# A change to a kernel

A Trainium2 kernel in Tile. Each change is traced through the code before it is run; then its result is given, and at the end why.

## The inputs

From the reference program:

~~~python
D_MODEL = 1024
BATCH = 1
SEQ = 256
DEPTH = 1
N_META = 16
BLOCK = 128
D_FF = 2816
EPS = 1e-6
NEG_INF = -1e30
MLA_HEADS = 8
MLA_Q_RANK = 256
MLA_KV_RANK = 128
MLA_NOPE_DIM = 64
MLA_ROPE_DIM = 32
MLA_QK_DIM = MLA_NOPE_DIM + MLA_ROPE_DIM
MLA_V_DIM = 64
ROPE_THETA = 10000.0
FOX_HEADS = 8
FOX_HEAD_DIM = 64
D_MIX = MLA_HEADS * MLA_V_DIM + FOX_HEADS * FOX_HEAD_DIM
IN_SPLITS = (MLA_Q_RANK, MLA_KV_RANK, MLA_ROPE_DIM, 3 * FOX_HEADS * FOX_HEAD_DIM, FOX_HEADS)
D_IN = sum(IN_SPLITS)
HG_HEADS = 8
HG_DK = 128
HG_DV = D_MODEL // HG_HEADS
HG_KW = HG_HEADS * HG_DK
HG_VW = HG_HEADS * HG_DV
HG_CHUNK = 32
CONV_WIDTH = D_MODEL
CONV_K = 31
IN_SIZES = (HG_KW, HG_KW, HG_VW, HG_VW, CONV_WIDTH, CONV_WIDTH, D_MODEL, D_MODEL)
IN_SPLITS_2 = tuple(int(s) for s in np.cumsum(IN_SIZES)[:-1])
N_IN = sum(IN_SIZES)
PEER_HEADS = 8
PEER_NKEYS = 128
PEER_EXPERTS = PEER_NKEYS * PEER_NKEYS
PEER_DQ = 256
PEER_TOPK = 16
PEER_BLOCK = 128
_drawn_inputs = setup_inputs
def setup_inputs(seed=0):
    out = dict(first_inputs(seed))
    for name, value in second_inputs(seed + 1).items():
        if name != "x":
            out[name + "_2"] = value
    return out
def setup_inputs(seed=0):
    import zlib
    import numpy as np
    out = dict(_drawn_inputs(seed))
    spreads = {}
    factors = {'g_ffn1': 5.328,
     'g_mix': 5.182,
     'g_cq': 8.0,
     'g_ckv': 8.0,
     'g_q_mla': 8.0,
     'g_k_mla': 8.0,
     'g_q_fox': 8.0,
     'g_k_fox': 8.0,
     'g_ffn2': 6.301,
     'ada_b_2': 3.912,
     'norm1_g_2': 8.0,
     'hg_norm_g_2': 45.881,
     'conv_b_2': 64.0,
     'conv_ln_g_2': 64.0,
     'conv_ln_b_2': 64.0,
     'norm2_g_2': 59.456,
     'final_g_2': 7.932}
    for name, (base, spread) in spreads.items():
        noise = np.random.default_rng([zlib.crc32(name.encode()), seed]).standard_normal(out[name].shape)
        drawn = base * np.exp(spread * noise) if base else spread * noise
        out[name] = jnp.asarray(drawn.astype(out[name].dtype))
    for name, factor in factors.items():
        out[name] = (out[name] * factor).astype(out[name].dtype)
    return out
~~~

## The kernel

This version passes the check below. Parts that the changes do not touch are left out, as marked.

~~~python
import math
from contextlib import ExitStack, contextmanager
import numpy as np
import concourse.bass as bass
import concourse.tile as tile
from concourse import mybir
from concourse._compat import with_exitstack
F32 = mybir.dt.float32
F32R = mybir.dt.float32r
BF16 = mybir.dt.bfloat16
U32 = mybir.dt.uint32
AF = mybir.ActivationFunctionType
ALU = mybir.AluOpType
AX = mybir.AxisListType
PSUM = bass.MemoryType.PSUM
EPS = 1e-6
NEG = -1e30
NM = 16
S = 256
T1 = NM + S
KC = 8
NF = 22
NH = 8
KEYS = 128
TOPK = 16
POOL_TAPS = 5
COLS = [
    ("g_ffn1", 8), ("g_mix", 8), ("g_ffn2", 8), ("norm1_g", 8), ("norm2_g", 8), ("hg_g", 8),
    ("conv_b", 8), ("ln_g", 8), ("ln_b", 8), ("final_g", 8), ("lb0", 8), ("lb1", 8), ("c", 8),
    ("ada_b", 48), ("g_cq", 2), ("g_ckv", 1), ("gq", 1), ("gk", 1), ("gks", 1), ("gqf", 1), ("gkf", 1),
    ("b_f", 1), ("conv_w", 248),
]
COL = {}
_o = 0
for _n, _w in COLS:
    COL[_n] = (_o, _w)
    _o += _w
NCOL = _o
@with_exitstack
def two_blocks(ctx: ExitStack, tc: tile.TileContext, A, out):
    nc = tc.nc
    act, vec, pool, pe = nc.scalar, nc.vector, nc.gpsimd, nc.tensor
    const = ctx.enter_context(tc.tile_pool(name="const", bufs=1))
    cols = const.tile([128, NCOL], F32, name="cols")
    nc.sync.dma_start(out=cols, in_=A["cols"])
    ident = const.tile([128, 128], F32, name="ident")
    ones = const.tile([128, 128], F32, name="ones")
    vec.memset(ones, 1.0)
    eps = const.tile([128, 1], F32, name="eps")
    vec.memset(eps, EPS)
    def col(name, k=0, p0=0, p1=128):
        o = COL[name][0] + k
        return cols[p0:p1, o:o + 1]
    xp = ctx.enter_context(tc.tile_pool(name="x", bufs=1))
    dram = ctx.enter_context(tc.tile_pool(name="hd", bufs=1, space=bass.MemoryType.DRAM))
    hs = ExitStack()
    hp = hs.enter_context(tc.tile_pool(name="h", bufs=1, side="right"))
    stages = ExitStack()
    sm = hs.enter_context(tc.tile_pool(name="sm", bufs=2, side="right"))
    wp = ctx.enter_context(tc.tile_pool(name="w", bufs=3))
    wx = stages.enter_context(tc.tile_pool(name="wx", bufs=1))
    streamed = [0]
    banks = []
    @contextmanager
    def psum(**tags):
        with tc.tile_pool(name="ps", bufs=1, space=PSUM) as p:
            banks.append((p, tags))
            yield
            banks.pop()
    def bank(name):
        p, tags = banks[-1]
        t = p.tile([128, 512], F32, name=name, tag=name, bufs=tags[name])
        return t
    def weights(ap, n=1024, e=None, parts=1, four=True):
        p = wx if four and streamed[0] % 4 == 3 else wp
        streamed[0] += 1
        raw = p.tile([128, 1024], F32, name="wraw")
        hi = p.tile([128, 1024], F32R, name="whi")
        lo = p.tile([128, 1024], F32R, name="wlo")
        for i in range(parts):
            c = slice(i * n // parts, (i + 1) * n // parts)
            nc.sync.dma_start(out=raw[:, c], in_=ap[:, c])
            act.copy(hi[:, c], raw[:, c])
            (e or vec).tensor_sub(lo[:, c], raw[:, c], hi[:, c])
        return hi, lo
    def mm3(o, wh, wl, xh, xl, first, last):
        pe.matmul(o, lhsT=wh, rhs=xh, start=first, stop=False)
        pe.matmul(o, lhsT=wh, rhs=xl, start=False, stop=False)
        pe.matmul(o, lhsT=wl, rhs=xh, start=False, stop=last)
    def project(o, w, xs, n=KC, t0=0, t1=None):
        hi, lo = w
        for k in range(n):
            c = slice(k * 128, (k + 1) * 128)
            xh, xl = xs[k]
            mm3(o, hi[:, c], lo[:, c], xh[:, t0:t1], xl[:, t0:t1], k == 0, k == n - 1)
    def rstd_of(o, ssum, n):
        act.activation(o, ssum, AF.Sqrt, bias=eps[:o.shape[0]], scale=1.0 / n)
        vec.reciprocal(o, o)
    def rstd_full(p, acc, n, T, name, b="sum"):
        s = bank(b)
        tc.keep_in_program_order(pe.matmul(s[:, :T], lhsT=ones, rhs=acc, start=True, stop=True))
        r = p.tile([128, T], F32, name=name, bufs=1)
        rstd_of(r, s[:, :T], n)
        return r
    def sum_squares(p, xs, T, e=None):
        e = e or pool
        acc = p.tile([128, T], F32, name="ss_acc", bufs=1)
        for k, x in enumerate(xs):
            sq = acc if k == 0 else p.tile([128, T], F32, name="ss_sq", bufs=2)
            if e is pool:
                pool.tensor_mul(sq, x, x)
            else:
                act.activation(sq, x, AF.Square)
            if k:
                e.tensor_add(acc, acc, sq)
        return acc
    def split_scaled(p, xs, gains, T, nm="x"):
        res = []
        for k, x in enumerate(xs):
            hi = p.tile([128, T1], F32R, name=f"{nm}h{k}", bufs=1)
            lo = p.tile([128, T1], F32R, name=f"{nm}l{k}", bufs=1)
            act.activation(hi[:, :T], x, AF.Copy, scale=gains[k])
            vec.scalar_tensor_tensor(lo[:, :T], x, gains[k], hi[:, :T], op0=ALU.mult, op1=ALU.subtract)
            res.append((hi, lo))
        return res
    def split(p, x, T, nm, bufs=1):
        hi = p.tile([x.shape[0], T], F32R, name=nm + "h", bufs=bufs)
        lo = p.tile([x.shape[0], T], F32R, name=nm + "l", bufs=bufs)
        act.copy(hi, x)
        vec.tensor_sub(lo, x, hi)
        return hi, lo
    rows = hp.tile([8, 12, 128], F32R, name="rows")
    first = weights(A["w1_gu"][0], parts=2)
    h = []
    for k in range(KC):
        t = hp.tile([128, T1], F32, name=f"h{k}")
        nc.sync.dma_start(out=t, in_=A["x"][k])
        h.append(t)
    nc.sync.dma_start(out=ident, in_=A["ident"])
    def ffn(xs, T, gname, wgu, wd, g0, g1, wg=None):
        with tc.tile_pool(name="ffn", bufs=2) as p, psum(mm=6, sum=1, ada=1):
# ... lines 142 to 146 left out
            def gate_up(f):
                res = []
                for e2 in range(2):
                    w = wg if wg and 2 * f + e2 == 0 else weights(wgu[2 * f + e2])
                    o = bank("mm")
                    project(o[:, :T], w, x3, t1=T)
                    res.append(o)
                return res
            ahead = [gate_up(0), gate_up(1)]
            r = rstd_full(sm, ss, 1024, T, "rstd")
            if wg:
                raw = p.tile([8, 12, 128], F32, name="raw", bufs=1)
                nc.sync.dma_start(out=raw, in_=A["rows"])
                pool.tensor_copy(rows, raw)
            for f in range(NF):
                pg, pu = ahead.pop(0)
                g = p.tile([128, T], F32, name="g")
                vec.tensor_mul(g, pg[:, :T], r)
                act.activation(g, g, AF.Silu)
                if f + 2 < NF:
                    ahead.append(gate_up(f + 2))
                u = p.tile([128, T], F32, name="u")
                vec.tensor_mul(u, pu[:, :T], r)
                vec.tensor_mul(u, u, g)
                a3.append(split(p, u, T, f"a{f}"))
                if f % 7 < rate:
                    next(side)
            tc.keep_in_program_order(act.activation(dry, eps, AF.Sqrt))
            for d in range(KC):
                for _ in range(2):
                    next(side, None)
                o = bank("mm")
                for n, (c0, nk) in enumerate(((0, 8), (8, 8), (16, 6))):
                    hi, lo = weights(wd[d, :, c0 * 128:(c0 + nk) * 128], nk * 128)
# ... lines 181 to 185 left out
    def mixer():
        es = ExitStack()
        p = es.enter_context(tc.tile_pool(name="mix", bufs=1))
        pw = es.enter_context(tc.tile_pool(name="mixw", bufs=2))
        es.enter_context(psum(mm=2, sum=1, sc=2, pt=1, pm=1, po=1))
        rope = p.tile([128, 2, T1], F32, name="rope")
        nc.sync.dma_start(out=rope, in_=A["rope"])
        masks = p.tile([128, 128 + NM + T1], F32, name="masks")
        nc.sync.dma_start(out=masks, in_=A["masks"])
        sel = p.tile([128, 12, 8], F32, name="sel")
        nc.sync.dma_start(out=sel, in_=A["sel"])
        es.enter_context(tc.manual_schedule(engines={mybir.EngineType.PE}))
        x3 = split_scaled(xp, h, [col("g_mix", k) for k in range(KC)], T1)
        ss = sum_squares(sm, h, T1)
        def win(i, t0, n, b="mm", ks=range(KC), o=None, w=None):
            o = o or bank(b)
            hi, lo = w or weights(A["w_in"][i], e=vec if i < 4 else pool)
            for k in ks:
                c = slice(k * 128, (k + 1) * 128)
                mm3(o[:, :n], hi[:, c], lo[:, c], x3[k][0][:, t0:t0 + n], x3[k][1][:, t0:t0 + n], k == 0, k == KC - 1)
            return o
        def by_token(src, name):
            o = bank("sum")
            for i in range(2):
                pe.transpose(o[:, 8 * i:8 * i + 8], src[:, i * 128:(i + 1) * 128], ident[:8, :8])
            t = p.tile([128, 2, 8], F32, name=name)
            vec.tensor_copy(t, o[:, :16].rearrange("p (a b) -> p a b", a=2))
            return t
        def head_rstd(o, n, T, name):
            q = p.tile([8, T1], F32, name=name)
            rstd_of(q[:, :T], o[:8, :T], n)
            return q[:, :T]
        eps2 = p.tile([128, 1], F32, name="eps2")
        vec.memset(eps2, EPS * EPS)
        guard = p.tile([128, 8], F32, name="guard")
# ... lines 221 to 224 left out
        rx = r[:, NM:]
        cqo.append(win(1, NM, S))
        ckvo = win(2, 0, T1, "sc")
        misc = win(3, 0, T1, "sc")
        for c in range(2):
            t = p.tile([128, S], F32, name=f"cq{c}")
            vec.tensor_mul(t, cqo[c][:, :S], rx)
            cq.append(t)
            hi, lo = (p.tile([128, S], F32R, name=f"cq{c}{n}") for n in "hl")
            act.activation(hi, t, AF.Copy, scale=col("g_cq", c))
            vec.scalar_tensor_tensor(lo, t, col("g_cq", c), hi, op0=ALU.mult, op1=ALU.subtract)
            cq3.append((hi, lo))
        ckv = p.tile([128, T1], F32, name="ckv")
        vec.tensor_mul(ckv, ckvo[:, :T1], r)
        sq_cq = sum_squares(pw, cq, S, vec)
        sq_ckv = pw.tile([128, T1], F32, name="ksq", bufs=3)
        act.activation(sq_ckv, ckv, AF.Square)
        kpe = p.tile([128, T1], F32, name="kpe")
        vec.tensor_mul(kpe[64:96], misc[64:96, :T1], r[64:96])
        kps = p.tile([128, T1], F32, name="kps")
        vec.tensor_mul(kps[64:96], misc[32:64, :T1], r[32:64])
        fl = p.tile([8, T1], F32, name="fl")
        vec.tensor_mul(fl, misc[0:8, :T1], r[0:8])
        FK, FQ, FV = [], [], [p.tile([128, 512], F32, name=f"FV{i}") for i in range(3)]
        fsq = {}
        def fox(dst, i, t0, T, nm):
            c = len(dst)
            o = bank("mm")
            w = weights(A["w_in"][i], e=pool)
            win(i, t0, T, ks=range(4), o=o, w=w)
            yield
            win(i, t0, T, ks=range(4, 8), o=o, w=w)
            dst.append(p.tile([128, T], F32, name=f"{nm}{c}"))
            vec.tensor_mul(dst[c], o[:, :T], r[:, t0:])
            t = p.tile([128, T1], F32, name=f"sq{c}")
            act.activation(t[:, :T], dst[c], AF.Square)
            fsq[nm, c] = t
            yield
        def foxes():
            for c in range(4):
                yield from fox(FK, 4 + c, 0, T1, "fk")
            for c in range(4):
                yield from fox(FQ, 8 + c, NM, S, "fq")
        parts = foxes()
        def step(n):
            for _ in range(n):
                next(parts)
        def sum_fox(nm, T):
            o = bank("sum")
            for c in range(4):
                pe.matmul(o[:8, :T], lhsT=sel[:, 8 + c], rhs=fsq[nm, c][:, :T], start=c == 0, stop=c == 3)
            return o
        step(1)
        rk_ = rstd_full(pw, sq_ckv, 128, T1, "rstd_ckv", "po")
        vec.scalar_tensor_tensor(ckv, ckv, col("g_ckv"), rk_, op0=ALU.mult, op1=ALU.mult)
        ckh, ckl = split(p, ckv, T1, "ckv")
        rot = p.tile([128, T1], F32, name="rot")
        vec.scalar_tensor_tensor(rot[64:96], kpe[64:96], col("gk", 0, 64, 96), rope[64:96, 0], op0=ALU.mult, op1=ALU.mult)
        vec.scalar_tensor_tensor(kps[64:96], kps[64:96], col("gks", 0, 64, 96), rope[64:96, 1], op0=ALU.mult, op1=ALU.mult)
        vec.tensor_add(rot[64:96], rot[64:96], kps[64:96])
        kpq = p.tile([128, T1], F32, name="kpq")
        pool.memset(kpq, 0.0)
        pool.tensor_mul(kpq[64:96], kpe[64:96], kpe[64:96])
        step(4)
        K = [p.tile([96, T1], F32, name=f"K{q}") for q in range(NH)]
        wkv = weights(A["w_ukv"], e=pool)
        ksq = []
        for c in range(4):
            o = bank("mm" if c % 2 else "sc")
            cs = slice(c * 128, (c + 1) * 128)
            mm3(o[:, :T1], wkv[0][:, cs], wkv[1][:, cs], ckh, ckl, True, True)
            t = pw.tile([128, T1], F32, name="ksq", bufs=3)
            act.activation(t, o[:, :T1], AF.Square)
            ksq.append(t)
            act.activation(K[2 * c][0:64], o[0:64, :T1], AF.Copy, scale=col("gk", 0, 0, 64))
            vec.tensor_scalar(K[2 * c + 1][0:64], o[64:128, :T1], col("gk", 0, 0, 64), None, op0=ALU.mult)
            if c == 1:
                ksum = bank("pt")
                pe.matmul(ksum[:8, :T1], lhsT=ones[:, :8], rhs=kpq, start=True, stop=False)
            if c == 2:
                for n in range(2):
                    pe.matmul(ksum[:8, :T1], lhsT=sel[:, 8 + n], rhs=ksq[n], start=False, stop=False)
        V = []
        for i, t0 in enumerate((NM, NM + 128, 0)):
            o = bank("mm" if i == 1 else "sc")
            mm3(o, ckh[:, t0:t0 + 128], ckl[:, t0:t0 + 128], wkv[0][:, 512:], wkv[1][:, 512:], True, True)
            t = p.tile([128, 512], F32, name=f"V{i}")
            if i < 2:
                act.copy(t, o)
            else:
                pool.memset(t, 0.0)
                act.copy(t[:NM], o[:NM])
            V.append(t)
        for n in range(2, 4):
            pe.matmul(ksum[:8, :T1], lhsT=sel[:, 8 + n], rhs=ksq[n], start=False, stop=n == 3)
        rk = split(p, head_rstd(ksum, 96, T1, "rk"), T1, "rk")
        step(3)
        vec.tensor_scalar(fl, fl, col("b_f", 0, 0, 8), None, op0=ALU.add)
        e = p.tile([8, T1], F32, name="fe")
        tc.keep_in_program_order(act.activation(e, fl, AF.Abs))
        act.activation(e, e, AF.Exp, scale=-1.0)
        act.activation(e, e, AF.Ln, bias=1.0)
        tc.keep_in_program_order(act.activation(dry, eps, AF.Sqrt))
        cum = [p.tile([8, S + T1], F32, name=f"cum{i}") for i in range(2)]
        for t in cum:
            pool.memset(t[:, :S], 0.0)
        vec.scalar_tensor_tensor(cum[0][:, S:], fl, 0.0, e, op0=ALU.min, op1=ALU.subtract)
        def run_sum():
            s = 1
            while s < T1:
                tc.keep_in_program_order(pool.tensor_add(cum[1][:, S:], cum[0][:, S:], cum[0][:, S - s:S - s + T1]))
                cum.reverse()
                s *= 2
                yield
        summing = run_sum()
        def add_more(n):
            for _ in range(n):
                next(summing, None)
        gg = p.tile([128, 1], F32, name="gg")
        vec.tensor_mul(gg, col("gqf"), col("gkf"))
        def scale_key(q):
            o = bank("pt" if q % 2 else "po")
            for n in range(2):
                pe.matmul(o[0:96, :T1], lhsT=rows[:, q, 0:96], rhs=rk[n], start=n == 0, stop=n == 1)
            vec.tensor_mul(K[q][0:64], K[q][0:64], o[0:64, :T1])
            vec.tensor_mul(K[q][64:96], rot[64:96], o[64:96, :T1])
        def scale_fox(c):
            o = bank("sum")
            for n in range(2):
                pe.matmul(o[:, :T1], lhsT=rows[:, 8 + c], rhs=rfk[n], start=n == 0, stop=n == 1)
            vec.scalar_tensor_tensor(FK[c], FK[c], gg, o[:, :T1], op0=ALU.mult, op1=ALU.mult)
        Q = []
        qsqs = []
        qsum = bank("pm")
        pe.matmul(qsum[:8, :S], lhsT=guard[:, :8], rhs=sq_cq, start=True, stop=False)
        def sum_q(q0, q1):
            for q in range(q0, q1):
                pe.matmul(qsum[:8, :S], lhsT=sel[0:96, q], rhs=qsqs[q], start=False, stop=q == NH - 1)
        for g in range(2):
            wh, wl = weights(A["w_uq"][g], e=pool)
            for q4 in range(4):
                q = 4 * g + q4
                o = bank("sc")
                for c in range(2):
                    cs = slice((q4 * 2 + c) * 128, (q4 * 2 + c + 1) * 128)
                    mm3(o[:, :S], wh[:, cs], wl[:, cs], cq3[c][0], cq3[c][1], c == 0, c == 1)
                t = pw.tile([96, S], F32, name="qsq", bufs=4)
                act.activation(t, o[0:96, :S], AF.Square)
                qsqs.append(t)
                qt = p.tile([96, S], F32, name=f"Q{q}")
                vec.scalar_tensor_tensor(qt, o[0:96, :S], col("gq", 0, 0, 96), rope[0:96, 0, NM:], op0=ALU.mult, op1=ALU.mult)
                t = pw.tile([96, S], F32, name="qsw")
                vec.scalar_tensor_tensor(t[64:96], o[96:128, :S], col("gq", 0, 96, 128), rope[96:128, 1, NM:], op0=ALU.mult, op1=ALU.mult)
                pool.tensor_add(qt[64:96], qt[64:96], t[64:96])
                Q.append(qt)
                if q == 1:
                    rfk = split(p, head_rstd(sum_fox("fk", T1), 64, T1, "rfk"), T1, "rfk")
# ... lines 382 to 392 left out
        PM = [p.tile([128, S], F32, name=f"PM{i}") for i in range(2)]
# ... lines 394 to 397 left out
        def decay(q):
# ... lines 399 to 401 left out
            add = pw.tile([128, n0 + T1], F32, name="decay", bufs=4)
# ... lines 403 to 410 left out
        def attend(n, qT, kT, rr, forget=False):
            q = n % 8
            add = decays.pop(q) if forget else masks
            sc = bank("sc")
            for i, c0, w in blocks:
                pe.matmul(sc[:, c0:c0 + w], lhsT=qT[:, i * 128:(i + 1) * 128], rhs=kT[:, :w], start=True, stop=True)
            P = pw.tile([128, n0 + T1], F32, name="P", bufs=4)
            mn = pw.tile([128, 2], F32, name="mn", bufs=4)
            sums = pw.tile([128, 2], F32, name="sums", bufs=4)
            for i, c0, w in blocks:
                x = P[:, c0:c0 + w]
                vec.tensor_tensor_reduce(x, sc[:, c0:c0 + w], add[:, c0:c0 + w], rr[:, i, q:q + 1], -NEG * 1e8,
                                         op0=ALU.add, op1=ALU.min, accum_out=mn[:, i:i + 1])
                act.activation(x, x, AF.Exp, scale=-1.0, bias=mn[:, i:i + 1], accum_out=sums[:, i:i + 1])
# ... lines 425 to 429 left out
        def turn(n):
            P = probs.pop(n)
# ... lines 432 to 434 left out
            pe.transpose(pt[:, 256:384], P[:, n0 + NM + 128:], ident)
            pm = bank("pm")
            pe.transpose(pm[:NM, 0:128], P[:, 0:NM], ident)
            pe.transpose(pm[:NM, 128:256], P[:, n0:n0 + NM], ident)
            PT = pw.tile([128, 384], F32, name="PT", bufs=3)
            act.copy(PT, pt[:, :384])
            act.copy(PM[n % 2][:NM], pm[:NM, :S])
            turned[n] = PT
        def weigh(c, vv):
            po = bank("po")
            for j in range(3):
                for e2 in range(2):
                    n = 2 * c + e2
                    vc = n % 8 * 64
                    ob = po[64 * e2:64 * e2 + 64]
                    PT = turned[n]
                    if j == 0:
# ... lines 452 to 456 left out
            if c < 4:
                o3.append(split(p, po[:, :S], S, f"o{c}"))
            else:
                hi, lo = (xp.tile([128, T1], F32R, name=f"x{n}{c}")[:, :S] for n in "hl")
                act.copy(hi, po[:, :S])
                vec.tensor_sub(lo, po[:, :S], hi)
                o3.append((hi, lo))
        pool.memset(FV[2], 0.0)
        def fox_values():
            def turn_values(c, t):
                o = bank("mm")
                for i in range(2):
                    pe.transpose(o[:, i * 128:(i + 1) * 128], t[:, NM + i * 128:NM + (i + 1) * 128], ident)
                pe.transpose(o[:NM, 256:384], t[:, :NM], ident)
                cs = slice(c * 128, (c + 1) * 128)
                act.copy(FV[0][:, cs], o[:, 0:128])
                act.copy(FV[1][:, cs], o[:, 128:256])
                act.copy(FV[2][:NM, cs], o[:NM, 256:384])
            t = None
            for c in range(4):
                o = bank("mm")
                w = weights(A["w_in"][12 + c], e=pool)
                win(12 + c, 0, T1, ks=range(4), o=o, w=w)
                if c:
                    turn_values(c - 1, t)
                yield
                win(12 + c, 0, T1, ks=range(4, 8), o=o, w=w)
                t = pw.tile([128, T1], F32, name="fvT")
                vec.tensor_mul(t, o[:, :T1], r)
                yield
            turn_values(3, t)
        def mla(n):
            attend(n, Q[n], K[n], rq_t)
        def forgetful(n):
            c, b = (n - 8) // 2, 64 * (n % 2)
            attend(n, FQ[c][b:b + 64], FK[c][b:b + 64], rfq_t, True)
        def rms_by_token(t, e, scale, mult, name):
            t = by_token(t, name)
            act.activation(t, t, AF.Sqrt, bias=e, scale=scale)
            vec.tensor_scalar(t, t, mult, None, op0=ALU.mult)
            i = p.tile([128, 2, 8], F32, name=name + "i")
            vec.reciprocal(i, t)
            return t, i
        sums = [p.tile([8, S], F32, name=f"{n}_sum") for n in ("q", "fq")]
        act.copy(sums[0], qsum[:8, :S])
# ... lines 502 to 509 left out
        mla(1)
        next(filler)
        add_more(1)
        mla(2)
        scale_fox(0)
        next(filler)
        add_more(2)
        cum3 = []
        wo = []
        def out_part(d, b, ks):
            if ks[0] == 0:
                wo.append((bank(b), weights(A["w_out"][d], e=pool if d in (1, 3) else vec)))
            o, (hi, lo) = wo[d]
            for k in ks:
                c = slice(k * 128, (k + 1) * 128)
                mm3(o[:, :S], hi[:, c], lo[:, c], o3[k][0], o3[k][1], k == 0, k == KC - 1)
            if ks[-1] == KC - 1:
                vec.tensor_add(hx[d], hx[d], o[:, :S])
        hx = [t[:, NM:] for t in h]
        for n in range(16):
            c = n // 2
            turn(n)
            if n == 3:
                cum = cum[0][:, S:]
                cum3 += [p.tile([8, T1], F32R, name=f"cum{n}") for n in "hl"]
# ... lines 535 to 542 left out
            if n < 8 and n != 6:
                next(filler, None)
            elif n == 8:
                out_part(0, "mm", range(0, 2))
            elif n == 9:
                out_part(0, "", range(2, 4))
            elif n == 10:
                out_part(1, "mm", range(0, 2))
            elif n == 11:
                out_part(1, "", range(2, 4))
# ... lines 553 to 566 left out
        for d in range(3):
            out_part(d, "", range(7, 8))
        for d, b in ((3, "pm"), (4, "mm"), (5, "po"), (6, "pt"), (7, "pm")):
            out_part(d, b, range(0, 8))
        es.close()
    def ada_parts(p, g0, g1):
        def finish(g, acc):
            o = bank("ada")
            for j in range(4):
                pe.matmul(o[:, j * 128:(j + 1) * 128], lhsT=acc[:, j * 128:(j + 1) * 128], rhs=ones, start=True, stop=True)
            c0 = COL["ada_b"][0] + 4 * g
            vec.tensor_add(ada[:, 4 * g:4 * g + 4], o.rearrange("p (a b) -> p a b", a=4)[:, :, 0], cols[:, c0:c0 + 4])
        prev = None
        for g in range(g0, g1):
            acc = p.tile([128, 512], F32, name="ada_acc", bufs=2)
            for k in range(KC):
                w = p.tile([128, 512], F32, name="ada_w", bufs=4)
                nc.sync.dma_start(out=w, in_=A["ada_w"][k * 128:(k + 1) * 128, g * 512:(g + 1) * 512])
                if k == 0:
                    act.activation(acc, w, AF.Copy, scale=sc[:, 0:1])
                else:
                    act.activation(w, w, AF.Copy, scale=sc[:, k:k + 1])
                    pool.tensor_add(acc, acc, w)
                if k == 3 and prev:
                    finish(*prev)
                if k % 2:
                    yield
            prev = (g, acc)
        yield
        finish(*prev)
    def gain_of(p, g0, gname):
        G = p.tile([128, KC], F32, name="gain", bufs=1)
        c0 = COL[gname][0]
        vec.tensor_scalar(G, ada[:, g0:g0 + 8], 1.0, None, op0=ALU.add)
        vec.tensor_mul(G, G, cols[:, c0:c0 + 8])
        return G
    def affine(p, xs, G, s0, r, T, nm, pt=None):
        pt = pt or sm
        res = []
        for k in range(KC):
            t = pt.tile([128, T], F32, name="aff")
            vec.scalar_tensor_tensor(t, xs[k], G[:, k:k + 1], r, op0=ALU.mult, op1=ALU.mult)
            hi = p.tile([128, T1], F32R, name=f"{nm}h{k}", bufs=1)[:, :T]
            lo = p.tile([128, T1], F32R, name=f"{nm}l{k}", bufs=1)[:, :T]
            sh = ada[:, s0 + k:s0 + k + 1]
            act.activation(hi, t, AF.Identity, bias=sh)
            vec.scalar_tensor_tensor(lo, t, sh, hi, op0=ALU.add, op1=ALU.subtract)
            res.append((hi, lo))
        return res
    def affine_raw(xs, G, s0):
        both = gp.tile([128, KC, 2, S + 2], F32R, name="raw", tag="gates")
        sh = ada[:, s0:s0 + 8, None].to_broadcast([128, KC, 2])
        act.copy(both[:, :, 0, S:], sh)
        vec.tensor_sub(both[:, :, 1, S:], sh, both[:, :, 0, S:])
        res = []
        for k in range(KC):
            hi, lo = both[:, k, 0], both[:, k, 1]
            act.activation(hi[:, :S], xs[k], AF.Copy, scale=G[:, k:k + 1])
            vec.scalar_tensor_tensor(lo[:, :S], xs[k], G[:, k:k + 1], hi[:, :S], op0=ALU.mult, op1=ALU.subtract)
            res.append((hi, lo))
        return res
    def from_raw(t, o, r, c):
        vec.tensor_copy(c, o[:, S:S + 1])
        vec.tensor_mul(t, o[:, :S], r)
        act.activation(t, t, AF.Identity, bias=c)
    def gated_mix():
        es = ExitStack()
        p = es.enter_context(tc.tile_pool(name="gm", bufs=1))
        pw = es.enter_context(tc.tile_pool(name="gmw", bufs=2))
        es.enter_context(psum(mm=3, lev=2, sum=1, po=1, osum=1))
        sel = p.tile([128, 12, 8], F32, name="sel")
        nc.sync.dma_start(out=sel, in_=A["sel"])
        lev = p.tile([128, 8, 128], U32, name="lev")
        nc.sync.dma_start(out=lev, in_=A["lev"])
        es.enter_context(tc.manual_schedule(engines={mybir.EngineType.PE}))
        raws = []
        def z(i):
            if raws and raws[0][0] == i:
                _, o, c = raws.pop(0)
                t = pw.tile([128, S], F32, name="zr", bufs=3)
                from_raw(t, o, r, c)
                return t
            o = bank("mm")[:, :S]
            hi, lo = weights(A["w_in_2"][i], e=pool)
            for k in range(KC):
                c = slice(k * 128, (k + 1) * 128)
                mm3(o, hi[:, c], lo[:, c], x3[k][0], x3[k][1], k == 0, k == KC - 1)
                yield
            return o
        W = 31
        cv = []
        oa = []
        glus = []
        csum = p.tile([128, S], F32, name="csum")
        def taps_of(c):
            glu = glus[c]
            y = p.tile([128, S], F32, name=f"cv{c}")
            y2 = pw.tile([128, S], F32, name="cv_odd")
            y3 = pw.tile([128, S], F32, name="cv_pool")
# ... lines 666 to 670 left out
            for j in range(2, n):
# ... lines 672 to 674 left out
                if j % 4 == 1 and n <= i < W - 1:
                    t = pw.tile([128, S], F32, name="cv_tap")
                    act.activation(t, glu[:, i:i + S], AF.Copy, scale=cols[:, w0 + i:w0 + i + 1])
                    pool.tensor_add(y3, y3, t)
                yield
            vec.tensor_add(y, y, y2)
            vec.tensor_add(y, y, y3)
            if c == 0:
                pool.tensor_copy(csum, y)
            else:
                pool.tensor_add(csum, csum, y)
            cv.append(y)
        def conv():
            for c in range(KC):
                yield from taps_of(c)
        taps = conv()
        def tap(n):
            for _ in range(n):
                next(taps, None)
        def gates_of(q):
            zi = yield from z(18 + 3 * q)
            vT = pw.tile([128, S], F32, name="vT")
            act.copy(vT, zi)
            zf = yield from z(16 + 3 * q)
            f = pw.tile([128, S], F32, name="f", bufs=3)
            act.activation(f, zf, AF.Sigmoid)
            act.activation(f, f, AF.Identity, scale=lb[:, 1, q:q + 1], bias=lb[:, 0, q:q + 1])
            kd = pw.tile([128, S], F32, name="kd", bufs=3)
            act.activation(kd, f, AF.Identity, scale=-1.0, bias=1.0)
            zq = yield from z(17 + 3 * q)
            qq = pw.tile([128, S], F32, name="qq", bufs=3)
            act.copy(qq, zq)
            qd = pw.tile([128, S], F32, name="qd", bufs=3)
            pool.tensor_mul(qd, qq, f)
            ca = yield from z(q)
            o = bank("sum")
            for i in range(2):
                pe.transpose(o[:, i * 128:(i + 1) * 128], vT[:, i * 128:(i + 1) * 128], ident)
            vv = pw.tile([128, S], F32, name="vv", bufs=3)
            act.copy(vv, o[:, :S])
            sc = pw.tile([128, 384], F32, name="sc", bufs=3)
            pool.memset(sc, 0.0)
            cb = yield from z(8 + q)
            g = pw.tile([128, S], F32, name="sig")
            act.activation(g, cb, AF.Sigmoid)
            glu = p.tile([128, W - 1 + S], F32, name=f"glu{q}")
            pool.memset(glu[:, :W - 1], 0.0)
            vec.tensor_mul(glu[:, W - 1:], ca, g)
            glus.append(glu)
            return f, kd, qq, qd, vv, sc
        def recurrence(f, kd, qq, qd, vv, sc):
            diag = sc.rearrange("p (a b) -> p a b", a=3)[:, 0:3:2]
            tot = f
            for L in range(9):
                a = qq if L == 0 else qd
                B = 1 if L == 0 else 1 << (L - 1)
# ... lines 731 to 737 left out
                if 1 <= L < 8:
# ... lines 739 to 744 left out
                    if L < 7:
                        nt = pw.tile([128, n], F32, name=f"tot{L}")
# ... lines 747 to 750 left out
                else:
                    act.copy(sc[:, 128:256], o[:, :128])
                tap(2 if L % 4 == 2 else 1)
                yield
        sig = []
        def sigmoid_times(q):
            o = yield from z(40 + q)
            g = pw.tile([128, S], F32, name="sig")
            act.activation(g, o, AF.Sigmoid)
            t = p.tile([128, S], F32, name=f"zg{q}", tag=f"oa{q}h")
            vec.tensor_mul(t, g, o)
            sig.append(t)
        def steps(it, n):
            for _ in range(n):
                try:
                    next(it)
                except StopIteration as end:
                    return end.value
        def both(its):
            for it in its:
                yield from it
        ss = sum_squares(sm, hx, S, vec)
        raw = affine_raw(hx, G1, 0)
        rc = p.tile([128, 4], F32, name="rc")
        for n, i in enumerate((18, 16, 17, 0)):
            o = bank("mm" if n < 2 else "lev")
            project(o[:, :S + 2], weights(A["w_in_2"][i], e=pool), raw, t1=S + 2)
            raws.append((i, o, rc[:, n:n + 1]))
            if n == 0:
                r = rstd_full(sm, ss, 1024, S, "rstd")
# ... lines 781 to 783 left out
        def end_head():
            pe.matmul(osum[:8, :S], lhsT=sel[:, len(oa) - 1], rhs=sq, start=len(oa) == 1, stop=len(oa) == NH)
        cur = steps(gates_of(0), 99)
        for q in range(NH):
# ... lines 788 to 793 left out
            nxt = nxt or steps(it, 99)
            vv, sc = cur[4:]
            ob = bank("po")
            pe.matmul(ob[:, :S], lhsT=vv[:, 0:128], rhs=sc[:, 0:S], start=True, stop=False)
            pe.matmul(ob[:, 128:S], lhsT=vv[:, 128:256], rhs=sc[:, S:], start=False, stop=True)
            x = p.tile([128, S], F32, name=f"oa{q}")
            act.copy(x, ob[:, :S])
            sq = pw.tile([128, S], F32, name="osq")
            act.activation(sq, x, AF.Square)
            oa.append(x)
            cur = nxt
        for n in range(5, NH):
            steps(sigmoid_times(n), 99)
            if n == 5:
                end_head()
                ro = p.tile([8, S], F32, name="ro")
                rstd_of(ro, osum[:8, :S], 128)
                rp = [pw.tile([128, S], F32R, name="osq")[:8] for _ in range(2)]
# ... lines 812 to 815 left out
        gates = gp.tile([128, 16, S + 2], F32, name="gates", tag="gates")
        gates = [gates[:, i, :S] for i in range(16)]
        for i in range(16):
            o = steps(z(48 + i), 99)
            act.activation(gates[i], o, AF.Sigmoid)
            if i < NH:
                o = bank("po")
                for n in range(2):
                    pe.matmul(o[:, :S], lhsT=rows[:, i], rhs=rp[n], start=n == 0, stop=n == 1)
                vec.scalar_tensor_tensor(oa[i], oa[i], col("hg_g", i), o[:, :S], op0=ALU.mult, op1=ALU.mult)
                vec.tensor_mul(oa[i], oa[i], sig[i])
                oa3.append(split(p, oa[i], S, f"oa{i}"))
            tap(6)
        for _ in taps:
            pass
        def heads_out(d):
            o = bank("mm")
            project(o[:, :S], weights(A["w_a"][d], e=pool), oa3)
            vec.tensor_mul(gates[d], gates[d], o[:, :S])
# ... lines 835 to 837 left out
        mean = p.tile([128, S], F32, name="mean")
        vec.tensor_scalar(mean, o[:, :S], 1.0 / 1024, None, op0=ALU.mult)
        for c in range(KC):
            vec.tensor_sub(cv[c], cv[c], mean)
            t = csum if c == 0 else pw.tile([128, S], F32, name="sig")
# ... lines 843 to 849 left out
        rr = p.tile([128, S], F32, name="rstd_cv")
# ... lines 851 to 854 left out
        for c in range(KC):
            vec.scalar_tensor_tensor(cv[c], cv[c], col("ln_g", c), rr, op0=ALU.mult, op1=ALU.mult)
            g = pw.tile([128, S], F32, name="sig")
            act.activation(g, cv[c], AF.Sigmoid, bias=col("ln_b", c))
            vec.scalar_tensor_tensor(cv[c], cv[c], col("ln_b", c), g, op0=ALU.add, op1=ALU.mult)
            cv3.append(split(p, cv[c], S, f"cv{c}"))
        m3 = []
        for d in range(KC):
            o = bank("mm")
            project(o[:, :S], weights(A["w_b"][d], e=pool if d % 2 else vec), cv3)
            vec.tensor_mul(gates[8 + d], gates[8 + d], o[:, :S])
            vec.tensor_add(gates[d], gates[d], gates[8 + d])
            hi = xp.tile([128, T1], F32R, name=f"xh{d}", bufs=1)[:, :S]
            lo = xp.tile([128, T1], F32R, name=f"xl{d}", bufs=1)[:, :S]
            act.copy(hi, gates[d])
            vec.tensor_sub(lo, gates[d], hi)
            m3.append((hi, lo))
        for d in range(KC):
            o = bank("mm")
            project(o[:, :S], weights(A["w_out_2"][d]), m3)
            vec.scalar_tensor_tensor(hx[d], o[:, :S], ada[:, 16 + d:17 + d], hx[d], op0=ALU.mult, op1=ALU.add)
        es.close()
    def experts(hx):
        NEGL = -3.0e38
        DIRECT = 22
        PACE = 2
        es = ExitStack()
        es.enter_context(psum(y0=1, y1=1, y2=1, y3=1, mm=2, sc=2))
        def wt(ap, e=None):
            return weights(ap, e=e, four=False)
        qp = es.enter_context(tc.tile_pool(name="qp", bufs=2))
        qt = [qp.tile([128, 2, S], F32, name="pair") for n in range(2)]
        tc.keep_in_program_order(act.activation(dry, eps, AF.Sqrt))
        ss = sum_squares(sm, hx, S, vec)
        hd = dram.tile([128, KC, S], F32, name="hd")
        for k in range(KC):
            nc.sync.dma_start(out=hd[:, k], in_=hx[k])
        G = gain_of(sm, 32, "norm2_g")
        raw = affine_raw(hx, G, 24)
        rp = []
        for n in range(4):
            o = bank(f"y{n}")
            project(o[:, :S + 2], wt(A["peer_wq"][n], pool), raw, t1=S + 2)
            rp.append(o)
            if n == 0:
                o = bank("mm")
                tc.keep_in_program_order(pe.matmul(o[:, :S], lhsT=ones, rhs=ss, start=True, stop=True))
                r = sm.tile([128, S], F32, name="rstd", bufs=1)
                rstd_of(r, o[:, :S], 1024)
        u3 = affine(xp, hx, G, 24, r, S, "x")
        rc = sm.tile([128, 4], F32, name="rc", bufs=1)
# ... lines 906 to 908 left out
        p = es.enter_context(tc.tile_pool(name="ex", bufs=1))
        iota = p.tile([128, 128], F32, name="iota")
        nc.sync.dma_start(out=iota, in_=A["iota"])
        acts = p.tile([128, KEYS, S], F32, name="acts")
        tabs = [p.tile([128, S], F32, name=n) for n in ("slot_i", "slot_j", "slot_g")]
        pv = es.enter_context(tc.tile_pool(name="exv", bufs=1))
        zb = pv.tile([128, 512], BF16, name="zb")
        vec.memset(zb, 0.0)
        et = ExitStack()
        pt = et.enter_context(tc.tile_pool(name="ext", bufs=2))
        gt = [pt.tile([128, NH], F32, name=f"gs{i}", bufs=1) for i in range(2)]
        st = [[pt.tile([128, NH, TOPK], F32, name=f"{n}{i}", bufs=1) for n in ("ei", "ej", "eg")] for i in range(2)]
        for q in range(NH):
            qs = qt[q] if q < 2 else qp.tile([128, 2, S], F32, name="pair")
            for e2 in range(2 if q > 1 else 0):
                o = bank("mm")
                project(o[:, :S], wt(A["peer_wq"][2 * q + e2], pool), u3, t1=S)
                act.copy(qs[:, e2], o[:, :S])
            kt = pt.tile([128, 2, KEYS], F32, name="keys", bufs=1)
            nc.sync.dma_start(out=kt, in_=A["peer_keys"][q])
            for i in range(2):
                o = bank("sc")
                for e2 in range(2):
                    pe.matmul(o[:, e2 * 128:(e2 + 1) * 128], lhsT=qs[:, e2, i * 128:(i + 1) * 128], rhs=kt[:, e2], start=True, stop=True)
                sc = acts[:, KEYS - 16 + i * NH + q].rearrange("p (a b) -> p a b", a=2)
                act.copy(sc, o[:, :S].rearrange("p (a b) -> p a b", a=2))
        for i in range(2):
            for q in range(NH):
                sc = acts[:, KEYS - 16 + i * NH + q].rearrange("p (a b) -> p a b", a=2)
                best = pt.tile([128, 2, TOPK], F32, name="best", bufs=1)
                idx = pt.tile([128, 2, TOPK], U32, name="idx", bufs=1)
                for e2 in range(2):
                    x = sc[:, e2]
                    vec.max(out=best[:, e2, 0:8], in_=x)
                    vec.max_index(out=idx[:, e2, 0:8], in_max=best[:, e2, 0:8], in_values=x)
# ... lines 944 to 946 left out
                idf = pt.tile([128, 2, TOPK], F32, name="idf", bufs=1)
                vec.tensor_copy(idf, idx)
                cand = pt.tile([128, TOPK, TOPK], F32, name="cand", bufs=1)
# ... lines 950 to 953 left out
                pos = pt.tile([128, TOPK], U32, name="pos", bufs=1)
# ... lines 955 to 959 left out
                ab = pt.tile([128, 2, TOPK], U32, name="ab", bufs=1)
                vec.tensor_scalar(ab[:, 0], pos, 4, None, op0=ALU.logical_shift_right)
                vec.tensor_scalar(ab[:, 1], pos, 15, None, op0=ALU.bitwise_and)
                abf = pt.tile([128, 2, TOPK], F32, name="abf", bufs=1)
                vec.tensor_copy(abf, ab)
                for e2 in range(2):
                    eq = pt.tile([128, TOPK, TOPK], F32, name="cand", bufs=1)
# ... lines 967 to 970 left out
        def expert_acts(m, e):
            o = bank("mm")
            for e2 in range(2):
                hi, lo = wt(A["peer_u"][2 * m + e2], e)
                for k in range(KC):
                    c = slice(k * 128, (k + 1) * 128)
                    mm3(o[:, e2 * S:(e2 + 1) * S], hi[:, c], lo[:, c], u3[k][0], u3[k][1], k == 0, k == KC - 1)
            return o.rearrange("p (a b) -> p a b", a=2)
        def softmaxes():
            for i in range(2):
# ... lines 981 to 988 left out
                for n in range(3):
                    o = bank("sc")
                    pe.transpose(o[:, :128], st[i][n].rearrange("p a b -> p (a b)"), ident)
                    vec.tensor_copy(tabs[n][:, i * 128:(i + 1) * 128], o[:, :128])
        def gates(t4, n):
            o = bank("sc")
            ts = slice(4 * t4, 4 * t4 + 4)
            oi = pg.tile([128, 4, 128], F32, name="oi", bufs=2)
            oj = pg.tile([128, 4, 128], F32, name="oj", bufs=2)
# ... lines 998 to 1010 left out
        for m in range(KEYS // 2):
            if m == DIRECT:
# ... lines 1013 to 1015 left out
                pg = eg.enter_context(tc.tile_pool(name="exg", bufs=2))
            o = expert_acts(m, pool)
            a = acts[:, 2 * m:2 * m + 2]
            if done:
                t = qp.tile([128, 2, S], F32, name="pair")
# ... lines 1021 to 1034 left out
        def weighed(i):
            return wt(A["peer_v"][i]), split(pv, acts[:, i], S, "ga", bufs=3)
        def add(w, d, last=False):
            (hi, lo), (ah, al) = w
            c = slice(d * 128, (d + 1) * 128)
            mm3(y[d // 2][:, (d % 2) * S:(d % 2 + 1) * S], hi[:, c], lo[:, c], ah, al, False, last)
# ... lines 1041 to 1050 left out
        pf = es.enter_context(tc.tile_pool(name="exf", bufs=1))
        hf = pf.tile([128, KC, S], F32, name="hf")
        nc.sync.dma_start(out=hf, in_=hd)
        tc.keep_in_program_order(act.activation(dry, eps, AF.Sqrt))
        sr, sqs = (qp.tile([128, 2, S], F32, name="pair") for _ in range(2))
        s_, r = sr[:, 0], sr[:, 1]
        for d in range(KC):
# ... lines 1058 to 1061 left out
            if 0 < d < KC - 1:
                vec.tensor_add(s_, s_, sq)
        o = bank("mm")
        pe.matmul(o[:, :S], lhsT=ones, rhs=s_, start=True, stop=False)
        pe.matmul(o[:, :S], lhsT=ones, rhs=sq, start=False, stop=True)
# ... lines 1067 to 1078 left out
    ada = const.tile([128, 48], F32, name="ada")
    dry = const.tile([128, 1], F32, name="dry")
    sc = const.tile([128, KC], F32, name="silu_c")
    act.activation(sc, cols[:, COL["c"][0]:COL["c"][0] + KC], AF.Silu)
    ffn(h, T1, "g_ffn1", A["w1_gu"], A["w1_d"], 0, 7, first)
    l0, l1 = (cols[:, COL[n][0]:COL[n][0] + 8] for n in ("lb0", "lb1"))
    lt = const.tile([128, 4, 8], F32, name="lbt")
# ... lines 1086 to 1091 left out
    lb = const.tile([128, 2, 8], F32, name="lb")
# ... lines 1093 to 1096 left out
    gp = hs.enter_context(tc.tile_pool(name="gp", bufs=1, side="right"))
# ... lines 1098 to 1101 left out
def _tiles(w):
    k, f = w.shape
    return np.ascontiguousarray(w.reshape(k // 128, 128, f // 128, 128).transpose(2, 1, 0, 3)).reshape(f // 128, 128, k)
def _cols(v):
    return v.reshape(-1, 128).T
def host(inp):
    f32 = np.float32
    g = {k: np.asarray(v) for k, v in inp.items()}
    for k in list(g):
        if k not in ("x", "meta_tokens", "c_2", "lb_logits_2", "final_g_2"):
            g[k] = g[k][0]
    A = {}
# ... lines 1114 to 1116 left out
    def ffn(nm):
        gu = np.stack([_tiles(g[nm + "_gate"]), _tiles(g[nm + "_up"])], axis=1)
        A[nm + "_gu"] = gu.reshape(2 * NF, 128, 1024)
        A[nm + "_d"] = _tiles(g[nm + "_down"])
# ... lines 1121 to 1135 left out
    def put(name, a, p0=0):
        o, n = COL[name]
        cols[p0:p0 + a.shape[0], o:o + n] = a
# ... lines 1139 to 1153 left out
    put("gqf", np.tile(g["g_q_fox"], 2)[:, None])
    put("gkf", np.tile(g["g_k_fox"], 2)[:, None])
# ... lines 1156 to 1192 left out
    for b in (1, 2, 4, 8, 16, 32, 64):
        lev.append((s // (2 * b) == t // (2 * b)) & (s % (2 * b) < b) & (t % (2 * b) >= b))
    A["lev"] = np.stack(lev, axis=1).astype(np.uint32)
    A["iota"] = np.tile(np.arange(128, dtype=f32)[None], (128, 1))
# ... lines 1197 to 1199 left out
    A["peer_v"] = np.ascontiguousarray(g["peer_v_2"]).reshape(KEYS, 128, 1024)
    return A
def kernel(**inputs):
    import concourse.bacc as bacc
# ... lines 1204 to 1207 left out
    for name, a in arrays.items():
        feed[f"in_{name}_dram"] = a
        A[name] = nc.dram_tensor(f"in_{name}_dram", a.shape, mybir.dt.from_np(a.dtype), kind="ExternalInput").ap()
    o = nc.dram_tensor("out_0_dram", (128, KC, S), F32, kind="ExternalOutput").ap()
# ... lines 1212 to 1216 left out
~~~

## The check

Each version is built for the chip and then run in the instruction-level simulator with its race detector on. The run must end, and the outputs must be finite and agree with the reference within bounds. A version can fail by a data race, a semaphore race, a deadlock, NaN or inf, wrong values, a read of memory that it has not written, or a refusal by the build. The simulator fills memory that was never written with NaN and refuses most reads of bytes that still belong to an earlier tile. Tile gives a tile its slot at its first write; tiles of one tag take their slots in the order in which the code first writes them, while other ready work may be reordered; a deadlock over slots is found when the kernel is built.

## Change 1, to the kernel above

~~~diff
--- before.py
+++ after.py
@@ -60,17 +60,18 @@
     wp = ctx.enter_context(tc.tile_pool(name="w", bufs=3))
     wx = stages.enter_context(tc.tile_pool(name="wx", bufs=1))
     streamed = [0]
+    ps = ctx.enter_context(tc.tile_pool(name="ps", bufs=1, space=PSUM))
     banks = []
     @contextmanager
     def psum(**tags):
-        with tc.tile_pool(name="ps", bufs=1, space=PSUM) as p:
-            banks.append((p, tags))
-            yield
-            banks.pop()
+        ids = iter(range(8))
+        banks.append({name: [next(ids) for _ in range(n)] for name, n in tags.items()})
+        yield
+        banks.pop()
     def bank(name):
-        p, tags = banks[-1]
-        t = p.tile([128, 512], F32, name=name, tag=name, bufs=tags[name])
-        return t
+        ids = banks[-1][name]
+        ids.append(ids.pop(0))
+        return ps.tile([128, 512], F32, name=name, tag=f"bank{ids[-1]}")
     def weights(ap, n=1024, e=None, parts=1, four=True):
         p = wx if four and streamed[0] % 4 == 3 else wp
         streamed[0] += 1
@@ -290,7 +291,7 @@
         wkv = weights(A["w_ukv"], e=pool)
         ksq = []
         for c in range(4):
-            o = bank("mm" if c % 2 else "sc")
+            o = bank(("sc", "pm", "sc", "po")[c])
             cs = slice(c * 128, (c + 1) * 128)
             mm3(o[:, :T1], wkv[0][:, cs], wkv[1][:, cs], ckh, ckl, True, True)
             t = pw.tile([128, T1], F32, name="ksq", bufs=3)
@@ -306,7 +307,7 @@
                     pe.matmul(ksum[:8, :T1], lhsT=sel[:, 8 + n], rhs=ksq[n], start=False, stop=False)
         V = []
         for i, t0 in enumerate((NM, NM + 128, 0)):
-            o = bank("mm" if i == 1 else "sc")
+            o = bank("pm" if i == 1 else "sc")
             mm3(o, ckh[:, t0:t0 + 128], ckl[:, t0:t0 + 128], wkv[0][:, 512:], wkv[1][:, 512:], True, True)
             t = p.tile([128, 512], F32, name=f"V{i}")
             if i < 2:
~~~

### Trace

1. The diff, in order.
- Hunk 1a: one PSUM pool `ps` (bufs=1) is opened on `ctx` for the whole kernel, replacing one pool per `psum(...)` block.
- Hunk 1b: `psum` hands ids 0..7 to the names in keyword order. `bank` rotates the name's id list and allocates a [128, 512] F32 tile tagged `bank{id}`.
- Hunk 2: the four `w_ukv` key projections go to sc, pm, sc, po instead of sc, mm, sc, mm.
- Hunk 3: the value projection for `i == 1` goes to pm instead of mm.

2. Ids and space. Does any block exhaust `iter(range(8))`?
- ffn: mm 6 + sum 1 + ada 1 = 8. mm is 0..5, sum 6, ada 7.
- mixer: 2+1+2+1+1+1 = 8. mm 0,1; sum 2; sc 3,4; pt 5; pm 6; po 7.
- gated_mix: 3+2+1+1+1 = 8. mm 0..2; lev 3,4; sum 5; po 6; osum 7.
- experts: 1+1+1+1+2+2 = 8. y0..y3 are 0..3; mm 4,5; sc 6,7.

Eight tags with one 2048-byte slot each make 16 KiB per partition. The Trainium skill, "PSUM — Partial Sum Buffer", gives 8 banks of 2 KiB, so the pool fills PSUM exactly. Lines 1067-1078, 1098-1101 and 1212-1216 are left out. No printed line opens another PSUM pool.

3. Rotation. For mixer mm = [0,1], the first call leaves [1,0] and gives `bank0`, the second gives `bank1`, the third `bank0`. Before the change a tile took any free slot of its tag. Now call k of a name with n ids must wait for the release of call k-n. With TensorE under `tc.manual_schedule(engines={mybir.EngineType.PE})`, a cycle appears if a tile k-n has a matmul that comes after tile k's first write, or a reader that depends on that write or on TensorE work behind it.

4. ffn, mm with 6 ids. `ahead = [gate_up(0), gate_up(1)]` takes calls 1-4 (banks 0-3). At f=0, `gate_up(2)` takes banks 4 and 5. At f=1, `gate_up(3)` takes banks 0 and 1, whose tiles f=0 read in `vec.tensor_mul(g, pg[:, :T], r)` and `vec.tensor_mul(u, pu[:, :T], r)`. At f=19, `gate_up(21)` takes calls 43 and 44 (banks 0, 1), held before by f=18, already read. Releases follow call order here.

5. mixer, the open fox tile. `fox` yields between its two halves, so its mm tile stays live across a yield. `step(1)` opens FK0. `step(4)` closes FK0, runs both halves of FK1, and opens FK2. Call FK2's bank X. It stays open through the key and value loops until `step(3)`.
With the old `bank("mm" if c % 2 else "sc")`, c=1 would take the other bank and c=3 would take X, ahead of FK2's second half in TensorE order. Hunks 2 and 3 remove every mm call from that span. `step(3)` then closes FK2, runs FK3 on the other bank, and opens FQ0 on X after `vec.tensor_mul(dst[c], o[:, :T], r[:, t0:])` and no other reader. No cycle forms in this span.

6. Hunk 2, trip by trip. Lines 221-224 are left out, so sc parity is taken from the printed `ckvo` and `misc` as banks 3 and 4.
- c=0: sc, bank 3, after `vec.tensor_mul(ckv, ckvo[:, :T1], r)`.
- c=1: pm, bank 6. No printed mixer line uses pm earlier. The previous tenant is ffn's `sum` tile, read by `rstd_of`. `ksum = bank("pt")` takes bank 5.
- c=2: sc, bank 4, after the three reads of `misc`.
- c=3: po, bank 7. The previous tile is the `rstd_full(..., "po")` sum. `ckh`, an input of this matmul, already depends on `rk_`, which read that tile.

The `ksq` tag has bufs=3: `sq_ckv`, then c=0,1,2,3. c=2 needs `sq_ckv` released, and c=3 needs `ksq[0]`, read by the `if c == 2` matmuls that precede c=3 on TensorE. The readers of each `o` depend only on earlier TensorE work.

7. Hunk 3. i=0 takes sc bank 3 after the readers of c=0. i=1 takes bank 6 after c=1's Square, Copy and `vec.tensor_scalar`. i=2 takes bank 4. `act.copy(t, o)` releases bank 6 before `qsum = bank("pm")` starts. `mm3(..., True, True)` opens each tile with start=True, so old written-bits do not matter, and all 128 × 512 elements are written. For i=2 only `o[:NM]` is read. `scale_key` later takes po after c=3's readers.

8. Remaining mixer mm users while a tile is open.
- Q loop: printed lines use sc and sum. Lines 382-392 are left out.
- `fox_values`, trip c≥1: `o` is call k, `turn_values(c - 1, t)` is call k+1, then the yield, then the second half of k. Call k+2 (next `o`) waits on k, finished. Call k+3 waits on k+1, read by three `act.copy`. At the start, c=0 is call 1, c=1 is call 2 and its turn is call 3, waiting on call 1, closed by `vec.tensor_mul(t, o[:, :T1], r)`. The final `turn_values(3, t)` waits on c=3's `o`, whose reader writes `t`, its own input.
- `out_part(0, "mm")` and `out_part(1, "mm")` are consecutive and hold both banks. The later `(4, "mm")` waits on d=0, closed in `for d in range(3)`. The bank for d=2 is in lines 553-566, left out. If it were sc, the printed 4-deep `P` buffers allow all 16 `attend` calls to be issued by n=12, but this is not settled by printed lines.

9. gated_mix. Raw projections: n=0,1 take mm banks 0,1 and n=2,3 take lev banks 3,4. `gates_of(0)` consumes 18, 16, 17, 0 through `from_raw`, and `z(8)` takes bank 2. In later heads `ca = z(q)` is held while `cb = z(8 + q)` is the next call, so the tile three calls back is already read. `z` yields with its tile open, and the interleave (788-793) and the bank inside `recurrence` (731-737) are left out. In the `gates` loop and the output loops each tile is read before the next call.

10. experts. y0..y3 have one id each, as before. mm and sc tiles in the printed lines are each read before two further calls: `rstd_of(r, o[:, :S], 1024)`, `act.copy(qs[:, e2], o[:, :S])`, `vec.tensor_copy(tabs[n]...)`. Lines 998-1010, 1021-1034 and 1041-1050 are left out.

11. Block boundaries. The pool close between blocks is gone. Reuse is now ordered by the tag: mixer's first `bank0` tile waits for the release of ffn's last `bank0` tile, which depends on all its accessors. That release needs only earlier-block work. Each tag is a single slot, so two live tiles never share a bank.

12. Weighing. The fault the rotation can create is a slot deadlock at build, and the printed case that would trigger it, mm calls under the open FK2 tile, is removed by hunks 2 and 3. The riskiest new access is the c=3 matmul into po, closed by `rk_ = rstd_full(pw, sq_ckv, 128, T1, "rstd_ckv", "po")` feeding `ckh`. A deadlock remains possible only through the left-out interleaves of steps 8 to 10. The forecast is that the version passes.

Verdict before the run: it passes the check (chance of passing: 72 in 100).

### Result

The version passed the check.

## Why change 1 passed

A near version deadlocked:

~~~text
DeadlockException: Deadlock detected!
Tile wraw_3595 (needed by I-3598, InstDMACopy from kernel.py::83) is waiting for a slot of tag 'wraw' (without tag= or offset=, a tile's tag is its name) of pool 'wx' (bufs=1); all of that tag's slots are held by wraw_3309.
Tile whi_3310 (needed by I-3313, InstTensorCopy from kernel.py::84) is waiting for a slot of tag 'whi' (without tag= or offset=, a tile's tag is its name) of pool 'wx' (bufs=1); all of that tag's slots are held by whi_3073.
[cut]
~~~

From that version to this one:

~~~diff
--- before.py
+++ after.py
@@ -292,5 +292,5 @@
         ksq = []
         for c in range(4):
-            o = bank("mm" if c % 2 else "sc")
+            o = bank(("sc", "pm", "sc", "po")[c])
             cs = slice(c * 128, (c + 1) * 128)
             mm3(o[:, :T1], wkv[0][:, cs], wkv[1][:, cs], ckh, ckl, True, True)
@@ -308,5 +308,5 @@
         V = []
         for i, t0 in enumerate((NM, NM + 128, 0)):
-            o = bank("mm" if i == 1 else "sc")
+            o = bank("pm" if i == 1 else "sc")
             mm3(o, ckh[:, t0:t0 + 128], ckl[:, t0:t0 + 128], wkv[0][:, 512:], wkv[1][:, 512:], True, True)
             t = p.tile([128, 512], F32, name=f"V{i}")
~~~

The new `bank` rotates strictly, so with `mm=2` a call waits for the release of the mm tile two calls back. This rule comes from the code: `ids.append(ids.pop(0))` with one slot per tag.

The weak place is the FK2 tile. `step(4)` leaves it half accumulated at the `yield` in `fox`, and only `step(3)` finishes it. The near version made three mm calls in that span: `c` = 1, `c` = 3 and `i == 1`. The second lands on FK2's bank. TensorE is held in program order by `tc.manual_schedule`, so that matmul waits for FK2's release, while FK2's second half stands behind it. The earlier kernel had the same lines, but `bufs=tags[name]` let each call take the free slot.

`bank(("sc", "pm", "sc", "po")[c])` and `bank("pm" if i == 1 else "sc")` leave no mm call in the span. Reverting only the `i == 1` line would give one mm call on the other bank (not run).

The message as printed names no PSUM tag, only `wraw` and `whi` of pool `wx`. These are likely downstream: `whi_3073` is released only after matmuls read it, TensorE is stopped, and `whi_3310` and then `wraw_3595` queue behind it.

On a chip. No chip run of this version is shown, and a pass in the simulator leaves that open.

The trace in hindsight. The forecast was right. Step 5 decided it: it counted the `fox` yields, found FK2 open, and placed the `c` = 3 call on its bank.

Step 5 is false at "opens FQ0 on X". `step(3)` resumes the generator three times, for FK2's second half, FK3's first half and FK3's second half, and stops at the last `yield` of FK3; FQ0 is opened only by a later resume. The verdict does not hang on this, since FK2 is closed by the first of the three resumes. Step 8's count holds: c=3's `o` is call 6, `turn_values(2, t)` call 7, and `turn_values(3, t)` call 8, which waits on call 6.

Step 6 (sc parity, first use of pm), step 8 (bank for d=2) and steps 9 and 10 rested on left-out lines. The pass settles that those interleaves form no slot cycle at build.

To carry over. When slot choice changes from any free slot of a tag to a fixed rotation, count the allocations of that name made while a generator holds a tile open across a `yield`. With TensorE in program order, the n-th later call on an n-bank name must not come before the open tile's last matmul.
